# A change to a kernel

A Trainium2 kernel in raw Bass. Each change is traced through the code before it is run; then its result is given, and at the end why.

## The inputs

From the reference program:

~~~python
D_MODEL = 2048
BATCH = 1
SEQ = 512
DEPTH = 1
DEC_BATCH = 8
DEC_SEQ = 4
PAST_LEN = 4096
PAGE_SIZE = 128
D_MIX = D_MODEL
D_GLA = D_MIX // 2
GLA_HEADS = 4
GLA_DK = D_GLA // 2 // GLA_HEADS
GLA_DV = D_GLA // GLA_HEADS
GLA_RANK = 16
GLA_TAU = 16.0
GLA_CHUNK = 64
D_CONV = D_MIX // 4
CONV_W = 3
D_CM = D_MIX // 4
CM_HEADS = 4
CM_HD = D_CM // CM_HEADS
CM_CHUNK = 128
D_FF = ((8 * D_MODEL + 3 * 256 - 1) // (3 * 256)) * 256
EPS = 1e-6
IN_SIZES = (GLA_HEADS * GLA_DK, GLA_HEADS * GLA_DK, D_GLA, D_GLA, GLA_RANK,
            D_CONV, D_CONV, D_CONV, D_CM, D_CM)
D_IN = sum(IN_SIZES)
kernel_name = "hybrid_gla_shortconv_chunkmlp_step"
_drawn_inputs = setup_inputs
def setup_inputs(seed: int = 0) -> dict:
    key = jax.random.key(seed)
    ks = jax.random.split(key, 24)
    nrm = lambda k, s: jax.random.normal(k, s, dtype=jnp.float32)
    return {
        "x_prompt": nrm(ks[0], (BATCH, SEQ, D_MODEL)),
        "x_sample": nrm(ks[1], (DEC_BATCH, DEC_SEQ, D_MODEL)),
        "state_gla": nrm(ks[2], (DEPTH, DEC_BATCH, GLA_HEADS, GLA_DK, GLA_DV)),
        "state_conv": nrm(ks[3], (DEPTH, DEC_BATCH, CONV_W - 1, D_CONV)),
        "norm1_g": 1.0 + 0.05 * nrm(ks[4], (DEPTH, D_MODEL)),
        "w_in": nrm(ks[5], (DEPTH, D_MODEL, D_IN)) * D_MODEL ** -0.5,
        "w_a2": nrm(ks[6], (DEPTH, GLA_RANK, GLA_HEADS * GLA_DK)) * GLA_RANK ** -0.5,
        "b_a": 0.1 * nrm(ks[7], (DEPTH, GLA_HEADS * GLA_DK)),
        "gla_g": 1.0 + 0.05 * nrm(ks[8], (DEPTH, D_GLA)),
        "conv_w": nrm(ks[9], (DEPTH, CONV_W, D_CONV)) * CONV_W ** -0.5,
        "conv_b": 0.01 * nrm(ks[10], (DEPTH, D_CONV)),
        "cm_ln_g": 1.0 + 0.05 * nrm(ks[11], (DEPTH, D_CM)),
        "cm_ln_b": 0.01 * nrm(ks[12], (DEPTH, D_CM)),
        "cm_ws": 0.1 * nrm(ks[13], (DEPTH, CM_HEADS, CM_CHUNK, CM_CHUNK)),
        "cm_bs": 1.0 + 0.1 * nrm(ks[14], (DEPTH, CM_HEADS, CM_CHUNK)),
        "w_out": nrm(ks[15], (DEPTH, D_MIX, D_MODEL)) * D_MIX ** -0.5,
        "norm2_g": 1.0 + 0.05 * nrm(ks[16], (DEPTH, D_MODEL)),
        "w_gate": nrm(ks[17], (DEPTH, D_MODEL, D_FF)) * D_MODEL ** -0.5,
        "w_up": nrm(ks[18], (DEPTH, D_MODEL, D_FF)) * D_MODEL ** -0.5,
        "w_down": nrm(ks[19], (DEPTH, D_FF, D_MODEL)) * D_FF ** -0.5,
        "final_g": 1.0 + 0.05 * nrm(ks[20], (D_MODEL,)),
    }
def setup_inputs(seed=0):
    import zlib
    import numpy as np
    out = dict(_drawn_inputs(seed))
    spreads = {}
    factors = {'gla_g': 3.239, 'conv_b': 8.0, 'cm_ln_b': 5.759, 'cm_bs': 3.194, 'norm2_g': 2.826}
    for name, (base, spread) in spreads.items():
        noise = np.random.default_rng([zlib.crc32(name.encode()), seed]).standard_normal(out[name].shape)
        drawn = base * np.exp(spread * noise) if base else spread * noise
        out[name] = __import__('jax').numpy.asarray(drawn.astype(out[name].dtype))
    for name, factor in factors.items():
        out[name] = (out[name] * factor).astype(out[name].dtype)
    return out
~~~

## The kernel

This version passes the check below. Parts that the changes do not touch are left out, as marked.

~~~python
from contextlib import ExitStack
import concourse.bass as bass
from concourse import mybir
F32 = mybir.dt.float32
F32R = mybir.dt.float32r
I32 = mybir.dt.int32
ALU = mybir.AluOpType
ACT = mybir.ActivationFunctionType
P = 128
D = 2048
KT = D // P
TP = 512
DB, DS = 8, 4
TS = DB * DS
T = TP + TS
QB = P + DS
TH = T // 2
HEADS, DK, DV, RANK = 4, 128, 256, 16
CHUNK = 64
# ... lines 20 to 24 left out
T_Q, T_K, T_CV, T_CU, T_V, T_CONV, T_R, N_IN = 1, 5, 9, 13, 17, 25, 37, 45
HK = KT // 2
CH = HK * P
RING = 4
RAW = 2
C_OUT = 2 * N_IN
C_ST = C_OUT + 2 * KT
NP = 7
PAIRS_H = (3, 3, 4, 4, 4, 4)
PAIR_AT = tuple(sum(PAIRS_H[:c]) for c in range(len(PAIRS_H)))
NCH = len(PAIRS_H)
BATCHES = KT // 4
NS = FT + NCH * BATCHES
HID_FORM = (0, 3, 6, 1, 4, 2, 5)
# ... lines 39 to 45 stand in the diff
B_AT = (19, 21, 23, 25, 27)
KDT_AT = 29
MU_AT, VAR_CM_AT, VVT_AT, ZC_AT = 28, 31, 34, (36, 38)
VT_AT = tuple(37 + 2 * i for i in range(8))
P_AT = (53, 57, 61, 65)
QS_AT = tuple(42 + i for i in range(8))
# ... lines 52 to 54 left out
BLOCKS = tuple((a * TH + at, skip, w) for a in range(2)
               for at, skip, w in ((0, 0, P), (P, 0, P), (TH - P, 3 * P - TH, TH - 2 * P)))
WARM = 14
NV_OUT = 12
# ... lines 59 to 62 left out
def mixer_plan():
    plan = {}
    for kind, places in (("var1", (VAR1_AT,)), ("z", Z_AT), ("b", B_AT), ("kdt", (KDT_AT,)), ("mu", (MU_AT,)),
                         ("var_cm", (VAR_CM_AT,)), ("vvt", (VVT_AT,)), ("zc", ZC_AT), ("vt", VT_AT), ("qs", QS_AT),
                         ("p", P_AT), ("s", S_AT), ("on", ON_AT)):
        for i, c in enumerate(places):
# ... lines 69 to 77 left out
def build(nc, xT, w_alr, w_in, w_out, w_gu, w_d4, w_d3, vecs, wa2, wm, wsbd, bs, s0, cbuf, ident, tri, maskA, maskS,
          bmask, yT, gla_p, gla_s, conv_o, cmv):
    with ExitStack() as ctx:
        def sb(name, shape, dt=F32):
            return ctx.enter_context(nc.sbuf_tensor(name, shape, dt))
        def sem(name):
            return ctx.enter_context(nc.semaphore(name))
# ... lines 85 to 96 left out
        with ExitStack() as late:
            late.enter_context(nc.sbuf_tensor("trunk_head", [P, 9, T], F32))
# ... lines 99 to 101 left out
        with ExitStack() as late:
            sg_hi = late.enter_context(nc.sbuf_tensor("sg_hi", [P, 3, HK, TH], F32R))
            sg_lo = late.enter_context(nc.sbuf_tensor("sg_lo", [P, 3, HK, TH], F32R))
            hst = late.enter_context(nc.sbuf_tensor("hst", [P, 4, T], F32))
            w_22 = late.enter_context(nc.sbuf_tensor("w_22", [P, CH], F32))
            w_12 = late.enter_context(nc.sbuf_tensor("w_12", [P, CH], F32))
# ... lines 108 to 117 left out
        S = sb("S", [P, HEADS, DV])
        with nc.sbuf_tensor("alw", [P, KT, P], F32R) as alw:
# ... lines 120 to 160 left out
        opf_hi, opf_lo = (o[:].rearrange("p k t -> p (k t)").rearrange("p (f k t) -> p f k t", f=4, k=HK)
                          for o in (op_hi, op_lo))
        xg = trf.rearrange("p (i b t) -> p i b t", i=HK, b=4)
        hid = tmp[:].rearrange("p a t -> p (a t)").rearrange("p (b t) -> p b t", b=4)
        hsf = hst[:].rearrange("p m t -> p (m t)")
        up_sb = hsf[:, 0:4 * TH].rearrange("p (q r t) -> p q r t", q=2, r=2)
# ... lines 167 to 174 stand in the diff
            return acc[t % 2][:, :, 0:TH]
        def two(ap):
            return ap.rearrange("p (a t) -> p a t", a=2)
        consts_in = sem("consts_in")
        alr_w_in = sem("alr_w_in")
        mid_in = sem("mid_in")
        x_in = [sem(f"x_in{i}") for i in range(8)]
        w_landed = [sem(f"w_landed{i}") for i in range(RAW)]
        hi_ready = sem("hi_ready")
        lo_ready = sem("lo_ready")
# ... lines 185 to 191 left out
        chunk_done = sem("chunk_done")
        acc_free = sem("acc_free")
# ... lines 194 to 221 left out
        xg_done = sem("xg_done")
        sg_h = sem("sg_h")
        sg_rdy = sem("sg_rdy")
        t_made = sem("t_made")
        t_hi = sem("t_hi")
        t_rdy = sem("t_rdy")
        blk_in = [sem(f"blk_in{i}") for i in range(4)]
        s_made = sem("s_made")
# ... lines 230 to 233 left out
        c_read = sem("c_read")
# ... lines 235 to 256 left out
        def number(piece):
            return order.index(piece) + 1
# ... lines 259 to 262 left out
        def done(n):
            return C_ST + n + 1
        def split(n):
            return C_ST + n - 1
# ... lines 267 to 274 left out
        def _(sp):
            def load(slot, src, c, cols=CH):
                if not isinstance(c, int) or c >= 4:
                    sp.wait_ge(hi_ready, c - 3)
                    sp.wait_ge(lo_ready, c - 3)
# ... lines 280 to 328 left out
            def load_block(s, j):
                if s < FT:
                    src = w_gu[4 * s + j]
                elif pairs_of(s) == 4:
                    src = w_d4[4 * (s - FT - 2 * BATCHES) + j]
                else:
                    src = w_d3[4 * (s - FT) + j]
                if s == 0:
                    if j < 2:
                        sp.wait_ge(hi_ready, C_ST - 3 + j)
                        sp.wait_ge(lo_ready, C_ST - 3 + j)
                elif j % 2:
                    sp.wait_ge(s_made, 4 * s - 1 + j // 2)
                else:
                    sp.wait_ge(lo_ready, split(NP * (s - 1) + 4 + j))
                sp.dma_start((w_11, w_21, w_22[:], w_12[:])[j][:, 0:columns(s)], src).then_inc(blk_in[j], 16)
            def spill_h(i):
                sp.wait_ge(acc_free, N_IN + 2 * i + 2)
                sp.dma_start(h_dram[:, 2 * i:2 * i + 2, :], hst[:, 2 * (i % 2):2 * (i % 2) + 2, :]).then_inc(h_out, 16)
            def spill_hidden(j):
                sp.wait_ge(hf_rdy, j + 1)
                for d, t in zip(hf_dram, (hf_hi, hf_lo)):
                    sp.dma_start(d.rearrange("f p j t -> p f j t")[:, :, j, :], t[:].bitcast(F32)).then_inc(hf_out, 16)
            def load_form(c, p):
                j, h, e = PAIR_AT[c], PAIRS_H[c], 4 * (c % 2)
                for d, t in zip(hf_dram, (form_hi, form_lo)):
                    sp.dma_start(t[p][:, e:e + h, :].bitcast(F32), d[HID_FORM[p], :, j:j + h, :])\
                        .then_inc(form_in[p], 16)
            def load_h(b):
                sp.dma_start(trunk[:, 4 * b:4 * b + 4, :], h_dram[:, 4 * b:4 * b + 4, :]).then_inc(h_in[b], 16)
            sp.wait_ge(stored, 16)
            for i in range(2):
                sp.wait_ge(s0_out[i], 16 * 4)
            for c in range(C_OUT, C_ST):
# ... lines 363 to 370 stand in the diff
            sp.dma_start(conv_o, cst[:]).then_inc(stored, 16)
            for s in range(1, FT):
                for j in (1, 3, 0, 2):
                    load_block(s, j)
                if s % 2 == 0 and s >= 4:
                    spill_hidden(s // 2 - 2)
# ... lines 377 to 379 left out
            for p, j in enumerate((1, 3, 0, None, 2, None, None)):
                if j is not None:
                    load_block(FT, j)
                sp.wait_ge(chunk_done, done(last + p))
                load_form(0, p)
            sp.wait_ge(h_out, 16 * HK)
            load_h(0)
            for s in range(FT + 1, NS):
                for j in (1, 3, 0, 2):
                    load_block(s, j)
# ... lines 390 to 397 left out
                if b and c < NCH - 1:
                    for p in ((0, 1, 2), (3, 4), (5, 6))[b - 1]:
                        if c:
                            sp.wait_ge(chunk_done, done(NP * (FT + BATCHES * c) - NP + p))
                        load_form(c + 1, p)
            for a in (1, 0):
                for k in range(0, KT, 2):
                    made, n = (out_v, k // 2 + 1) if k < NV_OUT else (out_p, (k - NV_OUT) // 2 + 1)
                    sp.wait_ge(made, n + (1 - a) * (NV_OUT if k < NV_OUT else KT - NV_OUT) // 2)
# ... lines 407 to 413 left out
        def _(pool):
# ... lines 415 to 433 left out
            for i, a in enumerate((1, 0)):
# ... lines 435 to 441 left out
        def _(act):
# ... lines 443 to 446 left out
            def load_tables(function):
                chain(nc.scalar.activation(one[:], one[:], function))
            def take():
                act.wait_ge(v_to_a, took.up())
            def split_hi(c, slot):
                act.wait_ge(w_landed[slot % RAW], landed(c, slot))
                if not isinstance(c, int) or c >= 6:
                    act.wait_ge(chunk_done, c - 3)
                nc.scalar.copy(w_hi[:, slot % RING, :], w_raw[:, slot % RAW, :]).then_inc(hi_ready, 1)
            act.wait_ge(zeroed, 1)
            load_tables(ACT.Sqrt)
# ... lines 458 to 460 left out
            nc.scalar.copy(alw[:, :, 0:RANK], al_raw.rearrange("p (k m) -> p k m", k=KT)).then_inc(alr_hi, 1)
# ... lines 462 to 466 left out
            def early(out, src):
                nc.scalar.copy(two(out), src).then_inc(acc_free, 1)
            act.wait_ge(alr_w, 1)
            for k in range(KT):
# ... lines 471 to 473 left out
                if k == HK:
                    split_hi(6, 6)
                    act.wait_ge(chunk_done, 4)
                    early(alr[0:2 * RANK, :], g23[0:2 * RANK, :, 0:TH])
                    early(qT[:, 0, :], accv(1))
            def split_s0_hi(i):
# ... lines 480 to 482 left out
                nc.scalar.copy(s0_hi[:, i % 2, :], S0[:, i % 2, :]).then_inc(s0_split_h, 1)
# ... lines 484 to 489 left out
            def post(kind, i):
                act.wait_ge(inter, number((kind, i)))
                last = None
                if kind == "var1":
                    last = nc.scalar.activation(two(rstd[:]), g01[:, :, 0:TH], ACT.Sqrt, bias=EPS, scale=1.0 / D)
# ... lines 495 to 521 left out
                elif kind == "var_cm":
                    last = nc.scalar.activation(two(lnb), g23[:, :, 0:TH], ACT.Sqrt, bias=EPS, scale=1.0 / (4 * P))
                elif kind == "vvt":
                    act.wait_ge(post_v, parts(V_KINDS, ("var_cm", 0)))
                    act.dma_start(cmv, mix[:, 12:16, TP:T]).then_inc(cmv_out, 16)
                    nc.scalar.copy(vvt[:, 2, :], g[2])
                    last = nc.scalar.copy(vvt[:, 3, :], g[3])
                elif kind == "p":
                    last = nc.scalar.copy(mix[:, 0:8, P * i:P * (i + 1)],
                                          g01[:].rearrange("p a (s t) -> p (a s) t", s=4))
                elif kind == "s":
                    if i == 1:
                        nc.scalar.copy(vs4[0:TS, :], vs)
                        nc.scalar.copy(vs4[2 * TS:3 * TS, :], vs).then_inc(a_to_v, 1)
                        last = nc.scalar.copy(mix[:, 0:8, TP:T], g[0][:, 0:8 * TS].rearrange("p (s t) -> p s t", s=8))
                elif kind == "on":
                    last = nc.scalar.activation(two(orstd), g01[:, :, 0:TH], ACT.Sqrt, bias=EPS, scale=1.0 / DV)
                if last is None:
                    last = act.nop()
# ... lines 541 to 551 left out
            def op_hi_tile(k):
                act.wait_ge(mix_done, 8 if k < 8 else k + 1)
                nc.scalar.copy(op_hi[:, k, :], mix[:, MIX_ORDER[k], :]).then_inc(op_h, 1)
            for c in range(3, C_OUT):
                act.wait_ge(chunk_done, c + 1)
                if c == C_OUT - 1:
                    evac(c // 2)
                    for k in range(HK, KT):
# ... lines 560 to 574 left out
                if c + 2 in QS_AT:
                    split_s0_hi(QS_AT.index(c + 2))
                if c == C_OUT - 2:
                    for k in range(HK):
                        op_hi_tile(k)
            def square(src, n):
                if n >= 2:
                    act.wait_ge(hsq_add, n if n < KT else n + 1)
                nc.scalar.activation(tmp[:, n % 2, :], src, ACT.Square).then_inc(hsq_done, 1)
# ... lines 584 to 599 stand in the diff
                act.wait_ge(c_read, 4 * s + piece + (1 if s < FT else 5))
            def to_sbuf(out, bank, s, ready):
                nc.scalar.copy(out[:, sides(s)], bank[:, sides(s), 0:TH]).then_inc(ready, 1)
            def seed_d(s):
                bank_read(s, C21)
                nc.scalar.copy(pd[:, sides(s), 0:TH], pb[:, sides(s), 0:TH]).then_inc(seeded_d, 1)
            def block_hi(s, idx):
                n = NP * s + idx
                act.wait_ge(chunk_done, done(n - 4))
                if idx == 1 and s >= 1:
                    seed_d(s - 1)
                if idx == 4:
                    bank_read(s, C22)
                    nc.scalar.copy(pb[:, sides(s), 0:TH], pa[:, sides(s), 0:TH]).then_inc(seeded, 1)
                if idx == 5:
                    if s == 0:
                        act.wait_ge(h_out, 16 * HK)
                    bank_read(s, C12)
                    to_sbuf(up_sb[:, :, 1, :], pc, s, p5_out)
                if idx == 6:
                    to_sbuf(up_sb[:, :, 0, :], pb, s, u2_out)
                if idx in (0, 3, 6):
                    act.wait_ge(blk_in[(0, 0, 0, 3, 0, 0, 2)[idx]], 16 * (s + 1))
                else:
                    act.wait_ge(s_made, 4 * s + (0, 1, 2, 0, 3, 4, 0)[idx])
                src = (w_11, w_s[:], w_s[:], w_12[:], w_11, w_s[:], w_22[:])[idx]
                w = columns(s)
                nc.scalar.copy(w_hi[:, (C_ST + n) % RING, 0:w], src[:, 0:w]).then_inc(hi_ready, 1)
# ... lines 628 to 630 left out
            def hidden_single_hi(q):
# ... lines 632 to 634 left out
                nc.scalar.copy(hf_hi[:, 0, :], hid[:, 0, :])
                nc.scalar.copy(hf_hi[:, 1:3, :], hid[:, 2:4, :]).then_inc(hid_h, 1)
            def hidden_t_hi(q):
                act.wait_ge(ht_made, 3 * (q // 2) + 3)
                nc.scalar.copy(hf_hi[:, 3:7, :], hid).then_inc(ht_hi, 1)
            def finish(m):
# ... lines 641 to 643 left out
                square(trunk[:, m, :], KT + m)
                nc.scalar.mul(trunk[:, m, :], trunk[:, m, :], vec[:, V_GF + m:V_GF + m + 1]).then_inc(y_scaled, 1)
            def finish_part(i):
                r, t = PARTS[i]
                act.wait_ge(y_part, i + 1)
                y = rows(BATCHES - 1)[:, :, r, t, :]
                if i < 2:
                    act.wait_ge(hsq_add, 2 * KT - 3 + i)
                nc.scalar.activation(sq4[i], y, ACT.Square).then_inc(part_sq, 1)
                act.wait_ge(part_sq, i + 1)
# ... lines 654 to 683 stand in the diff
                    block_hi(s, idx)
                    if s <= FT:
                        if idx == 0 and s >= 3 and s % 2:
                            hidden_t_hi(s - 2)
                        if idx == 3:
                            silu_gate(s - 1)
# ... lines 690 to 693 left out
                    if s == FT + 2 and idx == 0:
                        load_tables(ACT.Sqrt)
                    if s > TAIL and idx >= 3:
                        finish(4 * (s - 1 - TAIL) + idx - 3)
            act.wait_ge(chunk_done, done(NP * (NS - 1) + 4))
# ... lines 699 to 701 left out
            def column_std(a, n):
                act.wait_ge(var_done, n)
                nc.scalar.activation(colf[:, 3 * a:3 * a + 3], pa[:, a, 0:3], ACT.Sqrt, bias=EPS, scale=1.0 / D)\
# ... lines 705 to 708 left out
            for i, (a, bank) in enumerate(((1, pb), (0, pc))):
                act.wait_ge(factor_psum, 2 * i + 2)
                nc.scalar.copy(rstd[:, a * TH:(a + 1) * TH], bank[:, 1, 0:TH]).then_inc(factor_copy, 1)
        @block.tensor
        def _(pe):
            def products(t, slot, j, k, start, stop, rhs_hi, rhs_lo):
                w_h = w_hi[:, slot % RING, j * P:(j + 1) * P]
                w_l = w_lo[:, slot % RING, j * P:(j + 1) * P]
                for n, (w, x) in enumerate(((w_h, rhs_hi), (w_h, rhs_lo), (w_l, rhs_hi))):
# ... lines 718 to 721 left out
            def chunk(c, slot, t, par, ks, start, stop, rhs_hi=op_hi, rhs_lo=op_lo, ready=None):
                pe.wait_ge(hi_ready, c - 1)
                pe.wait_ge(lo_ready, c - 1)
                if start and not isinstance(t, int) or start and t > 2:
                    pe.wait_ge(acc_free, t - 1)
                for j, k in enumerate(ks):
                    if ready is not None:
                        ready(k)
                    last = products(par, slot, j, k, start and j == 0, stop and j == len(ks) - 1, rhs_hi, rhs_lo)
                last.then_inc(chunk_done, 1)
# ... lines 732 to 735 left out
            for k in range(KT):
                pe.wait_ge(op_rdy, k + 1)
                for n, x in enumerate((op_hi, op_lo)):
                    for a in range(2):
                        mm = nc.tensor.matmul(g23[:, a, 0:TH], alw[:, k, :], x[:, k, a * TH:(a + 1) * TH],
                                              start=(k == 0 and n == 0), stop=(k == KT - 1 and n == 1))
                        if k == KT - 1 and n == 1:
                            mm.then_inc(chunk_done, 1)
                if k % HK == 0:
                    pe.wait_ge(hi_ready, 1 + k // HK)
                    pe.wait_ge(lo_ready, 1 + k // HK)
                mm = products(1, 2 + k // HK, k % HK, k, k == 0, k == KT - 1, op_hi, op_lo)
                if k % HK == HK - 1:
                    mm.then_inc(chunk_done, 1)
# ... lines 750 to 759 left out
            def scores(i):
                for h in range(HEADS):
                    for r in (0, CHUNK):
                        tok = slice(i * P + r, i * P + r + CHUNK)
# ... lines 764 to 767 left out
            def piece(kind, i):
# ... lines 769 to 786 left out
                elif kind == "b":
                    if i == 0:
                        pe.wait_ge(acc_free, T_CV)
# ... lines 790 to 821 left out
                elif kind == "vt":
                    pe.wait_ge(acc_free, T_V + i + 1)
# ... lines 824 to 826 left out
                elif kind == "p":
                    tok = slice(P * i, P * (i + 1))
# ... lines 829 to 840 left out
                elif kind == "qs":
                    h, half = i // 2, i % 2
                    pe.wait_ge(s0_split, i + 1)
                    for b in range(4):
                        for n, x in enumerate((s0_hi, s0_lo)):
# ... lines 846 to 849 left out
                elif kind == "s":
                    for h in range(HEADS) if i < 2 else ():
# ... lines 852 to 854 left out
                        else:
                            for e in range(2):
                                out = g[0][:, (2 * h + e) * TS:(2 * h + e + 1) * TS]
                                cols = slice(h * DV + e * P, h * DV + (e + 1) * P)
# ... lines 859 to 870 left out
            for c in range(3, C_OUT):
                if c > 3:
                    t, half = c // 2, c % 2
                    chunk(c, c, t, t, range(HK * half, HK * (half + 1)), half == 0, half == 1)
                for kind, i in plan.get(c, ()):
                    piece(kind, i)
            def op_ready(base):
                def ready(k):
                    if k % 2 == 0:
                        pe.wait_ge(op_rdy, base + k + 2)
                return ready
            with pe.Fori(0, KT // 2) as i:
                for s in range(4):
                    half = s % 2
                    chunk(i * 4 + (C_OUT + s), C_OUT + s, i * 2 + (N_IN + s // 2), N_IN + s // 2,
                          range(HK * half, HK * (half + 1)), half == 0, half == 1,
                          ready=op_ready(KT) if s < 2 else None)
            banks = (pa, pc, pb, pa, pb, pc, pd)
            def product(c, n, sides, h, e=0, ready=None):
                slot, idx = (C_ST + n) % RING, n % NP
                pe.wait_ge(hi_ready, c - 1)
                pe.wait_ge(lo_ready, c - 1)
                fresh = idx < 2
                for q in sides:
                    out = banks[idx][:, q, 0:TH]
                    at = (q * h if len(sides) > 1 else 0)
                    for j in range(h):
                        if ready is not None:
                            ready(j)
                        w_h = w_hi[:, slot, (at + j) * P:(at + j + 1) * P]
                        w_l = w_lo[:, slot, (at + j) * P:(at + j + 1) * P]
                        x_h, x_l = form_hi[idx][:, e + j, :], form_lo[idx][:, e + j, :]
                        for i, (w, x) in enumerate(((w_h, x_h), (w_h, x_l), (w_l, x_h))):
# ... lines 904 to 906 left out
                last.then_inc(chunk_done, 1)
            def quad(c, n, s, first=False):
                side = (n // NP) % 2
                for idx in range(NP):
                    ready = None
                    if idx == 0:
                        pe.wait_ge(c_read, s * 4 + C11 + 1)
# ... lines 914 to 922 stand in the diff
                        pe.wait_ge(seeded, s + 1)
                    elif idx == 4:
                        pe.wait_ge(u2_out, s + 1)
                    elif idx == 5:
# ... lines 927 to 941 stand in the diff
                                                    start=True, stop=True, skip_group_check=True)
                        last.then_inc(var_done, 1)
                if first:
                    pe.wait_ge(std_done, 1)
            for q in range(4):
                quad(C_ST + NP * q, NP * q, q, first=q == 0)
            with pe.Fori(1, FT // 4) as i:
                for q in range(4):
                    quad(i * (4 * NP) + (C_ST + NP * q), NP * q, i * 4 + q)
            for s in range(FT, NS):
                ch, b = divmod(s - FT, BATCHES)
                for idx in range(NP):
                    if idx == 0:
                        pe.wait_ge(c_read, 4 * s + C11 + 5)
                    elif idx == 1:
                        pe.wait_ge(c_read, 4 * s + C12 + 5)
# ... lines 958 to 967 left out
                    product(C_ST + NP * s + idx, NP * s + idx, (0, 1), PAIRS_H[ch], 4 * (ch % 2))
            def column_sums(a, bufs):
                for n, buf in enumerate(bufs):
                    if a == 0 and n == 1:
                        pe.wait_ge(part_sq, 4)
                    for j in range(3):
                        at = BLOCKS[j][0]
                        last = nc.tensor.matmul(pa[:, a, j:j + 1], buf[:, at:at + P], onesf[:, 0:1],
                                                start=n == 0 and j == 0, stop=n == len(bufs) - 1, skip_group_check=True)
                last.then_inc(var_done, 1)
            def factor(a, bank, side):
                for j in range(3):
                    at, skip, w = BLOCKS[j]
                    last = nc.tensor.matmul(bank[:, side, at + skip:at + skip + w], onesf[:],
# ... lines 982 to 984 left out
            pe.wait_ge(c_read, 4 * NS + 4 + C12 + 1)
# ... lines 986 to 995 left out
        def _(dve):
# ... lines 997 to 1002 left out
            def f32(ap):
                return ap.bitcast(F32)
            def split_lo(c, slot):
                dve.wait_ge(hi_ready, c - 1)
                nc.vector.tensor_tensor(w_lo[:, slot % RING, :], w_raw[:, slot % RAW, :],
                                        f32(w_hi[:, slot % RING, :]), ALU.subtract).then_inc(lo_ready, 1)
            def op_lo_scaled(k, n, gcol):
                dve.wait_ge(op_h, n)
                nc.vector.scalar_tensor_tensor(out=op_lo[:, k, :], in0=trunk[:, k, :], scalar=vec[:, gcol:gcol + 1],
                                               in1=f32(op_hi[:, k, :]), op0=ALU.mult, op1=ALU.subtract)\
                    .then_inc(op_rdy, 1)
            dve.wait_ge(alr_hi, 1)
            nc.vector.tensor_tensor(alw[:, :, RANK:2 * RANK], al_raw.rearrange("p (k m) -> p k m", k=KT),
                                    f32(alw[:, :, 0:RANK]), ALU.subtract).then_inc(alr_w, 1)
# ... lines 1017 to 1020 left out
            for k in range(KT):
# ... lines 1022 to 1027 left out
                if k == HK:
                    split_lo(6, 6)
            def normalised(out, src, rows=P):
                nc.vector.tensor_tensor(out, src[0:rows, :, 0:TH], two(rstd[0:rows, :]), ALU.mult)\
                    .then_inc(acc_free, 1)
            def kd_out(i):
# ... lines 1034 to 1037 left out
                for q in (2, 3):
                    last = nc.vector.tensor_tensor(kd4[q * TS:(q + 1) * TS, :], g[1][0:TS, :], f32(kd4[0:TS, :]),
                                                   ALU.subtract)
# ... lines 1041 to 1043 left out
            def scores_out(i):
                tok = slice(i * P, (i + 1) * P)
# ... lines 1046 to 1054 left out
            def query_blocks(h):
# ... lines 1056 to 1058 left out
                return nc.vector.tensor_tensor(lo, q, f32(hi), ALU.subtract)
            def split_s0_lo(i):
# ... lines 1061 to 1067 left out
                nc.vector.tensor_tensor(s0_lo[:, i % 2, :], S0[:, i % 2, :], f32(s0_hi[:, i % 2, :]), ALU.subtract)\
# ... lines 1069 to 1078 left out
            def post(kind, i):
                dve.wait_ge(inter, number((kind, i)))
                last = None
                if kind == "var1":
                    dve.wait_ge(post_a, parts(A_KINDS, (kind, i)))
                    chain(nc.vector.reciprocal(rstd[:], rstd[:]))
                    dve.wait_ge(acc_free, 3)
# ... lines 1086 to 1088 left out
                elif kind == "z":
                    for j in (range(4) if i == 0 else (4,)):
# ... lines 1091 to 1095 left out
                        last = nc.vector.scalar_tensor_tensor(out=loga[0:rows, j, :], in0=g[j % 4][0:rows, :],
                                                              scalar=0.0, in1=loga[0:rows, j, :],
                                                              op0=ALU.min, op1=ALU.subtract)
                elif kind == "b":
                    w = P if i < 4 else TS
                    n, lc = (2, CHUNK) if i < 4 else (DB, DS)
                    tok = slice(i * P, i * P + w)
# ... lines 1103 to 1110 left out
                    nc.vector.tensor_tensor(x4, b4[:, :, lc - 1:lc].to_broadcast([P, HEADS * n, lc]), x4,
                                            ALU.subtract).then_inc(v_to_a, 1)
# ... lines 1113 to 1120 left out
                    if i < 4:
                        eg, first = heads(ex_g), heads(ex_p)[:, :, 0:CHUNK]
                        chain(nc.vector.tensor_tensor(first, kT[:, :, i * P:i * P + CHUNK], eg[:, :, 0:CHUNK],
                                                      ALU.mult))
                        nc.vector.tensor_tensor(eg[:, :, 0:CHUNK], first, decay(2 * i + 1), ALU.mult)
# ... lines 1126 to 1207 left out
                elif kind == "s":
                    if i == 0:
                        last = nc.vector.copy_predicated(ATs, mS[2 * TS:], g[0][2 * TS:3 * TS, 0:HEADS * TS])
                    elif i == 1:
                        take()
                        for q in (1, 3):
                            last = nc.vector.tensor_tensor(vs4[q * TS:(q + 1) * TS, :], vs, f32(vs4[2 * TS:3 * TS, :]),
                                                           ALU.subtract)
# ... lines 1216 to 1236 left out
                if last is None:
                    last = dve.nop()
# ... lines 1239 to 1261 left out
            def evac(t):
                if t < T_CV:
                    normalised(two((qT if t < T_K else kT)[:, (t - T_Q) % 4, :]), acc[t % 2])
                elif t < T_V:
# ... lines 1266 to 1268 left out
                    dve.wait_ge(acc_free, t + 1)
                    dve.nop().then_inc(v_to_a, 1)
# ... lines 1271 to 1278 left out
                elif t < T_R:
# ... lines 1280 to 1283 left out
                    if part >= 1:
                        dve.wait_ge(acc_free, t + 1)
# ... lines 1286 to 1290 left out
                else:
                    i = t - T_R
                    normalised(two(tmp[:, i % 2, :]), acc[t % 2])
                    dve.wait_ge(acc_free, t + 1)
                    dve.nop().then_inc(v_to_a, 1)
# ... lines 1296 to 1298 left out
            def op_lo_tile(k):
                dve.wait_ge(op_h, KT + k + 1)
                nc.vector.tensor_tensor(op_lo[:, k, :], mix[:, MIX_ORDER[k], :], f32(op_hi[:, k, :]), ALU.subtract)\
                    .then_inc(op_rdy, 1)
            for c in range(3, C_OUT):
                dve.wait_ge(chunk_done, c + 1)
                if c == C_OUT - 1:
                    evac(c // 2)
                    for k in range(HK, KT):
# ... lines 1308 to 1318 left out
                if c + 2 in QS_AT:
                    split_s0_lo(QS_AT.index(c + 2))
                if c == C_OUT - 2:
                    for k in range(HK):
                        op_lo_tile(k)
            def residual(m):
                dve.wait_ge(acc_free, N_IN + m)
                if m % 2 == 0 and m >= 4:
                    dve.wait_ge(h_out, 8 * m - 16)
                nc.vector.tensor_tensor(two(hst[:, m % 4, :]), acc[(N_IN + m) % 2][:, :, 0:TH], two(trunk[:, m, :]),
                                        ALU.add).then_inc(acc_free, 1)
# ... lines 1330 to 1334 left out
            def differences(b, made, at):
                nc.vector.tensor_tensor(b[:, 0:2, :], b[:, 1::2, :], b[:, 0:2, :], ALU.subtract).then_inc(made, 1)
                dve.wait_ge(made, at + 1)
                nc.vector.tensor_tensor(b[:, 3, :], b[:, 3, :], b[:, 0, :], ALU.subtract).then_inc(made, 1)
                dve.wait_ge(made, at + 2)
                nc.vector.tensor_tensor(b[:, 2, :], b[:, 2, :], b[:, 3, :], ALU.subtract).then_inc(made, 1)
            def forms(i):
                dve.wait_ge(xg_done, 2 * i + 2)
                dve.wait_ge(sg_h, i + 1)
                nc.vector.tensor_tensor(sg_lo[:, 0, i, :], xg[:, i, 0, :], f32(sg_hi[:, 0, i, :]), ALU.subtract)
                nc.vector.tensor_tensor(sg_lo[:, 1:3, i, :], xg[:, i, 2:4, :], f32(sg_hi[:, 1:3, i, :]), ALU.subtract)\
# ... lines 1346 to 1355 stand in the diff
                w, slot = columns(s), (C_ST + n) % RING
                dve.wait_ge(hi_ready, split(n))
                nc.vector.tensor_tensor(w_lo[:, slot, 0:w], src[:, 0:w], f32(w_hi[:, slot, 0:w]), ALU.subtract)\
                    .then_inc(lo_ready, 1)
            def sum_block(s, i):
                w = columns(s)
                if i == 0:
                    dve.wait_ge(blk_in[1], 16 * (s + 1))
                    dve.wait_ge(blk_in[2], 16 * (s + 1))
                    if s:
                        dve.wait_ge(lo_ready, split(NP * s - 2))
                    out, x, y, op = w_s, w_21, w_22, ALU.add
                elif i == 1:
                    dve.wait_ge(lo_ready, split(NP * s + 1))
                    out, x, y, op = w_s, w_s, w_11, ALU.subtract
                elif i == 2:
                    out, x, y, op = w_11, w_11, w_21, ALU.subtract
                else:
                    dve.wait_ge(blk_in[3], 16 * (s + 1))
                    dve.wait_ge(lo_ready, split(NP * s + 2))
                    out, x, y, op = w_s, w_12, w_s, ALU.subtract
                nc.vector.tensor_tensor(out[:, 0:w], x[:, 0:w], y[:, 0:w], op).then_inc(s_made, 1)
            def outputs(s, piece):
                q, n, up_q = s % 2, NP * s, up_sb[:, s % 2]
                b = (s - FT) % BATCHES
                dve.wait_ge(chunk_done, done(n + (3, 4, 5, 6)[piece]))
                if s < FT:
                    if piece == C11:
                        if s == 0:
                            dve.wait_ge(h_out, 16 * HK)
# ... lines 1386 to 1389 left out
                        nc.vector.tensor_tensor(gate[:, 0:TH], pa[:, q, 0:TH], rstd[:, 0:TH], ALU.mult)\
                            .then_inc(c_read, 1)
                    elif piece == C22:
                        dve.wait_ge(p5_out, s + 1)
                        dve.wait_ge(seeded_d, s + 1)
                        nc.vector.tensor_tensor(up[:, TH:T], pb[:, q, 0:TH], up_q[:, 1, :], ALU.add)\
                            .then_inc(c_read, 1)
                    elif piece == C12:
                        dve.wait_ge(u2_out, s + 1)
                        nc.vector.tensor_tensor(gate[:, TH:T], pc[:, q, 0:TH], up_q[:, 0, :], ALU.add)\
                            .then_inc(c_read, 1)
                        dve.wait_ge(c_read, 8 + 4 * s + C12 + 1)
# ... lines 1402 to 1404 left out
                    else:
                        nc.vector.tensor_tensor(up[:, 0:TH], pd[:, q, 0:TH], rstd[:, 0:TH], ALU.mult)\
                            .then_inc(c_read, 1)
                    return
                y = rows(b)
                if piece == C11:
                    if s < FT + BATCHES:
                        dve.wait_ge(h_in[b], 16)
                    nc.vector.tensor_tensor(y[:, :, 0, 0, :], y[:, :, 0, 0, :], pa[:, :, 0:TH], ALU.add)\
                        .then_inc(c_read, 1)
                elif piece == C22:
# ... lines 1416 to 1419 left out
                    nc.vector.tensor_tensor(y[:, :, 1, 1, :], y[:, :, 1, 1, :], pb[:, :, 0:TH], ALU.add)\
                        .then_inc(c_read, 1)
                elif piece == C12:
                    nc.vector.tensor_tensor(y[:, :, 0, 1, :], y[:, :, 0, 1, :], pc[:, :, 0:TH], ALU.add)\
                        .then_inc(c_read, 1)
                else:
                    nc.vector.tensor_tensor(y[:, :, 1, 0, :], y[:, :, 1, 0, :], pd[:, :, 0:TH], ALU.add)\
                        .then_inc(c_read, 1)
                    if TAIL <= s < NS - 1:
                        dve.wait_ge(c_read, 8 + 4 * s + C21 + 1)
                        dve.nop().then_inc(y_done, 1)
                if s == NS - 1:
                    dve.wait_ge(c_read, 8 + 4 * s + piece + 1)
                    dve.nop().then_inc(y_part, 1)
# ... lines 1434 to 1437 left out
            def hidden_forms(q):
                dve.wait_ge(hid_h, q // 2 + 1)
                nc.vector.tensor_tensor(hf_lo[:, 0, :], hid[:, 0, :], f32(hf_hi[:, 0, :]), ALU.subtract)
                chain(nc.vector.tensor_tensor(hf_lo[:, 1:3, :], hid[:, 2:4, :], f32(hf_hi[:, 1:3, :]), ALU.subtract))
                differences(hid, ht_made, 3 * (q // 2))
            def hidden_t_lo(q):
                dve.wait_ge(ht_hi, q // 2 + 1)
                nc.vector.tensor_tensor(hf_lo[:, 3:7, :], hid, f32(hf_hi[:, 3:7, :]), ALU.subtract).then_inc(hf_rdy, 1)
            dve.wait_ge(acc_free, N_IN)
            nc.vector.memset(rstd[:], 0.0).then_inc(hsq_add, 1)
            dve.wait_ge(x_back, 16 * 4)
            dve.wait_ge(stored, 16)
            for i in range(2):
                dve.wait_ge(s0_out[i], 16 * 4)
            for c in range(C_OUT, C_ST):
# ... lines 1453 to 1460 stand in the diff
                    if c + 4 == C_ST:
                        sum_block(0, 0)
                    block_lo(0, c + 4 - C_ST)
# ... lines 1464 to 1483 stand in the diff
                        outputs(s - 1, C11)
                    if idx == 1:
# ... lines 1486 to 1497 stand in the diff
                    if idx == 3:
                        sum_block(s, 3)
                    if idx == 4 and s <= FT:
                        hidden(s - 1)
                    if idx == 5 and s <= FT and s % 2 == 0:
# ... lines 1503 to 1521 left out
            dve.nop().then_inc(part_add, 4)
            outputs(NS - 1, C21)
            def diagonal(a, n):
                js = slice(3 * a, 3 * a + 3)
# ... lines 1526 to 1548 left out
def kernel(**inputs):
# ... lines 1550 to 1560 left out
    parts, at = [], 0
    for n in (HEADS * DK, HEADS * DK, HEADS * DV, HEADS * DV, RANK, 512, 512, 512, 512, 512):
        parts.append(w[:, at:at + n])
        at += n
# ... lines 1565 to 1622 left out
~~~

## The check

Each version is built for the chip and then run in the instruction-level simulator with its race detector on. The run must end, and the outputs must be finite and agree with the reference within bounds. A version can fail by a data race, a semaphore race, a deadlock, NaN or inf, wrong values, a read of memory that it has not written, or a refusal by the build. The simulator fills memory that was never written with NaN and refuses most reads of bytes that still belong to an earlier tile. The race detector takes semaphore waits and drains, with what follows from them, as order. Queue order serves between TensorE's matmuls and transposes, except in the row-tile case below; on another engine it does not order a compute instruction's write after an earlier compute instruction's read, whatever the distance. It also counts as data races, when nothing orders them, two engines on one PSUM bank and 32-partition quadrant, reads included; two matmuls from different row tiles of one tiling mode into one bank and quadrant; and two Pool instructions in which different Q7 cores both read or both write the same 16 partitions, the cores being counted from each operand's start partition. A wait on an engine's compute instruction covers its earlier compute instructions. Most reads of SBUF or PSUM bytes last written under another tensor's name are refused, padding included.

## Change 1, to the kernel above

~~~diff
--- before.py
+++ after.py
@@ -39,7 +39,8 @@
 TAIL = NS - BATCHES
 C11, C22, C12, C21 = range(4)
 PARTS = ((0, 0), (1, 1), (0, 1), (1, 0))
-T_AT = (1, 2, 4, 6)
+T_OF = (0, 3, 1, 2)
+T_LAST = HK - 1
 MIX_ORDER = list(range(HK, KT)) + list(range(HK))
 VAR1_AT = 6
 Z_AT = (8, 11)
@@ -167,8 +168,8 @@
         gu = hsf[:, 4 * TH:].rearrange("p (g t) -> p g t", g=2)
         gate, up = gu[:, 0, :], gu[:, 1, :]
         sq4 = [b.rearrange("p (q t) -> p q t", q=2) for b in (tmp[:, 0, :], tmp[:, 1, :], gate, up)]
-        form_hi = (sg_hi[:, 0], opf_hi[:, 0], opf_hi[:, 3], sg_hi[:, 1], opf_hi[:, 1], sg_hi[:, 2], opf_hi[:, 2])
-        form_lo = (sg_lo[:, 0], opf_lo[:, 0], opf_lo[:, 3], sg_lo[:, 1], opf_lo[:, 1], sg_lo[:, 2], opf_lo[:, 2])
+        form_hi = (sg_hi[:, 0], opf_hi[:, 0], opf_hi[:, 1], sg_hi[:, 1], opf_hi[:, 2], sg_hi[:, 2], opf_hi[:, 3])
+        form_lo = (sg_lo[:, 0], opf_lo[:, 0], opf_lo[:, 1], sg_lo[:, 1], opf_lo[:, 2], sg_lo[:, 2], opf_lo[:, 3])
         h_dram = nc.dram_tensor("h_dram", (P, KT, T), F32).ap()
         hf_dram = [nc.dram_tensor(f"hf_dram{i}", (NP, P, FT // 2, TH), F32).ap() for i in range(2)]
         def accv(t):
@@ -363,8 +364,10 @@
                 load(c, w_out[c - C_OUT], c)
                 if c >= C_OUT + 10 and (c - C_OUT - 10) % 4 == 0:
                     spill_h((c - C_OUT - 10) // 4)
-            for j in (1, 2, 0, 3):
-                load_block(0, j)
+                if c in (C_ST - 4, C_ST - 3):
+                    load_block(0, c - C_ST + 6)
+            load_block(0, 0)
+            load_block(0, 1)
             spill_h(6)
             spill_h(7)
             sp.wait_ge(mix_done, 8)
@@ -584,16 +587,21 @@
             def residual_out(m):
                 act.wait_ge(acc_free, N_IN + m + 1)
                 nc.scalar.mul(trunk[:, m, :], hst[:, m % 4, :], vec[:, V_G2 + m:V_G2 + m + 1]).then_inc(xg_done, 1)
-                square(hst[:, m % 4, :], m)
+                if m < KT - 1:
+                    square(hst[:, m % 4, :], m)
             def single_hi(i):
                 act.wait_ge(xg_done, 2 * i + 2)
                 nc.scalar.copy(sg_hi[:, 0, i, :], xg[:, i, 0, :])
                 nc.scalar.copy(sg_hi[:, 1:3, i, :], xg[:, i, 2:4, :]).then_inc(sg_h, 1)
-            def form_t_hi(f, n):
-                if n == 0:
-                    act.wait_ge(chunk_done, C_ST)
-                    act.wait_ge(t_made, 3 * HK)
-                nc.scalar.copy(opf_hi[:, f], xg[:, :, f, :]).then_inc(t_hi, 1)
+            def last_single_hi(i):
+                act.wait_ge(xg_done, KT - 1 + i)
+                b = slice(0, 1) if i == 0 else slice(1, 3)
+                t = slice(0, 1) if i == 0 else slice(2, 4)
+                nc.scalar.copy(sg_hi[:, b, T_LAST, :], xg[:, T_LAST, t, :]).then_inc(sg_h, 1)
+            def form_t_hi(f, at, end, made):
+                act.wait_ge(chunk_done, C_ST - 1 if f < 2 else C_ST)
+                act.wait_ge(t_made, made)
+                nc.scalar.copy(opf_hi[:, f, at:end], xg[:, at:end, T_OF[f], :]).then_inc(t_hi, 1)
             def sides(s):
                 return slice(s % 2, s % 2 + 1) if s < FT else slice(0, 2)
             def bank_read(s, piece):
@@ -654,30 +662,38 @@
                 for q in range(2):
                     m = KT - 4 + 2 * q + r
                     nc.scalar.mul(y[:, q, :], y[:, q, :], vec[:, V_GF + m:V_GF + m + 1]).then_inc(y_scaled, 1)
+            load_tables(ACT.Sqrt)
             for c in range(C_OUT, C_ST):
                 act.wait_ge(chunk_done, c + 1)
                 i, s = divmod(c - C_OUT, 4)
+                if c == C_ST - 2:
+                    form_t_hi(0, 0, HK, 3 * T_LAST + 1)
                 if s % 2:
                     residual_out(2 * i + s // 2)
+                if c == C_ST - 1:
+                    last_single_hi(1)
                 if c + 4 < C_ST:
                     split_hi(c + 4, c + 4)
                 else:
                     block_hi(0, c + 4 - C_ST)
                 if s == 0 and i:
                     single_hi(i - 1)
-            single_hi(HK - 1)
-            form_t_hi(0, 0)
-            form_t_hi(3, 1)
+                if c == C_ST - 3:
+                    last_single_hi(0)
+                if c == C_ST - 2:
+                    form_t_hi(1, 0, T_LAST, 3 * T_LAST)
+            form_t_hi(1, T_LAST, HK, 3 * T_LAST + 3)
             block_hi(0, 4)
-            form_t_hi(2, 2)
-            form_t_hi(1, 3)
+            square(hst[:, 3, :], KT - 1)
+            form_t_hi(2, 0, HK, 3 * HK + 1)
             block_hi(0, 5)
-            block_hi(0, 6)
             act.wait_ge(var_done, 1)
             for a, t in enumerate((pc, pd)):
                 last = nc.scalar.activation(rstd[:, a * TH:(a + 1) * TH], t[:, 1, 0:TH], ACT.Sqrt, bias=EPS,
                                             scale=1.0 / D)
             last.then_inc(std_done, 1)
+            form_t_hi(3, 0, HK, 3 * HK + 1)
+            block_hi(0, 6)
             load_tables(ACT.Silu)
             for s in range(1, NS):
                 for idx in range(NP):
@@ -914,9 +930,9 @@
                         if first:
                             def ready(j):
                                 if j == 0:
-                                    pe.wait_ge(sg_rdy, HK - 1)
-                                if j == HK - 1:
-                                    pe.wait_ge(sg_rdy, HK)
+                                    pe.wait_ge(sg_rdy, T_LAST)
+                                if j == T_LAST:
+                                    pe.wait_ge(sg_rdy, T_LAST + 1)
                     elif idx == 1:
                         pe.wait_ge(c_read, s * 4 + C12 + 1)
                     elif idx == 2:
@@ -927,15 +943,27 @@
                         pe.wait_ge(p5_out, s + 1)
                     elif idx == 6:
                         pe.wait_ge(seeded_d, s + 1)
-                    if first and idx in T_AT:
-                        pe.wait_ge(t_rdy, T_AT.index(idx) + 1)
+                    if first and idx == 1:
+                        pe.wait_ge(t_rdy, 1)
+                    if first and idx == 2:
+                        def ready(j):
+                            if j == 0:
+                                pe.wait_ge(t_rdy, 2)
+                            if j == T_LAST:
+                                pe.wait_ge(t_rdy, 3)
+                    if first and idx in (3, 5):
+                        pe.wait_ge(sg_rdy, T_LAST + 2)
+                    if first and idx == 4:
+                        pe.wait_ge(t_rdy, 4)
+                    if first and idx == 6:
+                        pe.wait_ge(t_rdy, 5)
                     if first and idx == 0:
                         pe.wait_ge(hi_ready, C_ST - 1)
                         pe.wait_ge(sg_rdy, 1)
                         nc.tensor.matmul(pd[:, 0, 0:TH], w_hi[:, C_ST % RING, 0:P], form_hi[0][:, 0, :], start=True,
                                          stop=True, skip_group_check=True)
                     product(c + idx, n + idx, (side,), HK, ready=ready)
-                    if first and idx == 4:
+                    if first and idx == 2:
                         pe.wait_ge(hsq_add, KT + 1)
                         for a, t in enumerate((pc, pd)):
                             last = nc.tensor.matmul(t[:, 1, 0:TH], onesf[:], rstd[:, a * TH:(a + 1) * TH],
@@ -1346,10 +1374,22 @@
                     .then_inc(sg_rdy, 1)
                 dve.wait_ge(sg_rdy, i + 1)
                 differences(xg[:, i], t_made, 3 * i)
-            def form_t_lo(f, n):
-                dve.wait_ge(t_hi, n + 1)
-                nc.vector.tensor_tensor(opf_lo[:, f], xg[:, :, f, :], f32(opf_hi[:, f]), ALU.subtract)\
-                    .then_inc(t_rdy, 1)
+            def last_single_lo(i):
+                b = slice(0, 1) if i == 0 else slice(1, 3)
+                t = slice(0, 1) if i == 0 else slice(2, 4)
+                dve.wait_ge(xg_done, KT - 1 + i)
+                dve.wait_ge(sg_h, T_LAST + 1 + i)
+                nc.vector.tensor_tensor(sg_lo[:, b, T_LAST, :], xg[:, T_LAST, t, :], f32(sg_hi[:, b, T_LAST, :]),
+                                        ALU.subtract).then_inc(sg_rdy, 1)
+                dve.wait_ge(sg_rdy, T_LAST + 1 + i)
+            def last_difference(out, x, y, n):
+                b = xg[:, T_LAST]
+                nc.vector.tensor_tensor(b[:, out, :], b[:, x, :], b[:, y, :], ALU.subtract).then_inc(t_made, 1)
+                dve.wait_ge(t_made, 3 * T_LAST + n)
+            def form_t_lo(f, at, end, n):
+                dve.wait_ge(t_hi, n)
+                nc.vector.tensor_tensor(opf_lo[:, f, at:end], xg[:, at:end, T_OF[f], :], f32(opf_hi[:, f, at:end]),
+                                        ALU.subtract).then_inc(t_rdy, 1)
             def block_lo(s, idx):
                 n = NP * s + idx
                 src = (w_11, w_s[:], w_s[:], w_12[:], w_11, w_s[:], w_22[:])[idx]
@@ -1453,8 +1493,15 @@
                 dve.wait_ge(chunk_done, c + 1)
                 i, s = divmod(c - C_OUT, 4)
                 m = 2 * i + s // 2
+                if c == C_ST - 2:
+                    form_t_lo(0, 0, HK, 1)
                 if s % 2:
                     residual(m)
+                if m == KT - 2 and s % 2:
+                    dve.wait_ge(acc_free, N_IN + KT - 1)
+                    dve.nop().then_inc(c_read, 1)
+                if c == C_ST - 1:
+                    break
                 if c + 4 < C_ST:
                     split_lo(c + 4, c + 4)
                 else:
@@ -1464,20 +1511,33 @@
                     if c + 4 == C_ST + 1:
                         sum_block(0, 1)
                         sum_block(0, 2)
-                    if c + 4 == C_ST + 3:
+                    if c + 4 == C_ST + 2:
                         sum_block(0, 3)
+                if s == 1 and i:
+                    forms(i - 1)
+                if c == C_ST - 3:
+                    last_single_lo(0)
+                    last_difference(0, 1, 0, 1)
                 if s % 2 == 0 and m:
                     add_square(m - 1)
-                if s == 2 and i:
-                    forms(i - 1)
+                if c == C_ST - 2:
+                    form_t_lo(1, 0, T_LAST, 2)
             dve.wait_ge(acc_free, N_IN + KT)
-            dve.nop().then_inc(c_read, 8)
-            forms(HK - 1)
-            for n, f in enumerate((0, 3, 2, 1)):
-                form_t_lo(f, n)
+            dve.nop().then_inc(c_read, 7)
+            last_single_lo(1)
+            last_difference(1, 3, 1, 2)
+            last_difference(3, 3, 0, 3)
+            last_difference(2, 3, 2, 4)
+            form_t_lo(1, T_LAST, HK, 3)
+            block_lo(0, 3)
+            block_lo(0, 4)
             add_square(KT - 1)
-            for idx in (4, 5, 6):
-                block_lo(0, idx)
+            form_t_lo(2, 0, HK, 4)
+            block_lo(0, 5)
+            form_t_lo(3, 0, HK, 5)
+            block_lo(0, 6)
+            block_lo(1, 0)
+            sum_block(1, 0)
             for s in range(1, NS):
                 for idx in range(NP):
                     if idx == 0:
@@ -1486,12 +1546,14 @@
                         outputs(s - 1, C12)
                     if idx == 2:
                         outputs(s - 1, C21)
-                    block_lo(s, idx)
+                    if s > 1 or idx:
+                        block_lo(s, idx)
                     if idx == 0:
                         if s >= 3 and s % 2 and s <= FT + 1:
                             hidden_t_lo(s - 2)
                         outputs(s - 1, C22)
-                        sum_block(s, 0)
+                        if s > 1:
+                            sum_block(s, 0)
                     if idx == 1:
                         sum_block(s, 1)
                         sum_block(s, 2)
~~~

### Trace

1. The hunks in order.
- `T_AT` becomes `T_OF = (0, 3, 1, 2)` and `T_LAST = 7`.
- `form_hi`/`form_lo` reindex the `opf` quarters.
- SP loads blocks 2 and 3 of step 0 inside the output loop, then 0 and 1.
- ACT: row 15's square moves, `last_single_hi` and `form_t_hi(f, at, end, made)` are new, and the loop and its tail are reordered (`sg_h`, `t_hi`, `hi_ready`).
- PE: new `t_rdy`/`sg_rdy` waits; the variance matmuls move to idx 2.
- DVE: `last_single_lo`, `last_difference` and a sliced `form_t_lo` are new.
- DVE: `c_read` is raised 1 then 7, and `block_lo(1, 0)` and `sum_block(1, 0)` are hoisted.

2. Numbers: N_IN = 45, C_OUT = 90, C_ST = 122, HK = 8, TH = 272. `xg[:, 7]` is trunk rows 14 (blocks 0, 1) and 15 (blocks 2, 3).

3. Form mapping: does each product keep its form? Before, idx 1, 2, 4, 6 read blocks 0, 3, 1, 2. Now they read quarters 0, 1, 2, 3, filled from `T_OF[f]` = 0, 3, 1, 2. The operands are the same. `load_form` goes through the same tuples, so it agrees too.

4. Overwriting `op_hi`/`op_lo`: quarter f covers rows 4f to 4f+3. Chunk 120 (even half) is the last reader of rows 0–7. `form_t_hi` waits `C_ST - 1` = 121 for f < 2, which is chunk 120's completion, and 122 otherwise. `form_t_lo` follows through `t_hi`. Closed.

5. SP: `load_block(0, 2)` is issued at c = 118 and `load_block(0, 3)` at 119. Then j = 0 waits hi/lo 119 and j = 1 waits 120. The split of chunk 121 is done at c = 117 and brings both counts to 120, so DVE's `sum_block(0, 0)` at c = 118, which needs blocks 1 and 2, is fed. Spills 0–5 are issued by c = 120 ahead of those loads. `residual(14)` needs `h_out` 8·14−16 = 96 = 6·16, which they supply. No cycle here.

6. Counts of the singles. `single_hi(0..6)` gives `sg_h` 7; `last_single_hi(0)` at c = 119 gives 8, and (1) at c = 121 gives 9. Their `xg_done` waits are 15 and 16, met by `residual_out(14)` and `(15)`. DVE's `forms(0..6)` run at s == 1, the last at c = 119, giving `sg_rdy` 7. `last_single_lo` waits `sg_h` 8 and 9 and raises `sg_rdy` to 8 and 9. PE waits 7 then 8 in idx 0, and 9 for idx 3 and 5, whose operands are `sg[1]` and `sg[2]`. These match.

7. Counts of the differences. Seven calls give `t_made` 21, and the four `last_difference` calls give 22 to 25. Form 0 waits 22. Form 1's first part waits 21 and reads only rows 0–6; its last part waits 24, after block 3 is made. Forms 2 and 3 wait 25. `t_hi` runs 1–5 in the order 0, 1a, 1b, 2, 3, as do the DVE waits. PE's `t_rdy` waits are 1, then 2 and 3, then 4, then 5. ACT has read the untransformed blocks before DVE overwrites them, since DVE waits `sg_h` first. Closed.

8. Tail order: can it hang? `block_hi(0, 4)` needs idx 0 done. PE idx 0 needs `c_read` 1, `sg_rdy` 8 and hi/lo 121, none of which wait for it. `block_hi(0, 5)` needs idx 1, fed by `t_rdy` 1. Row 15's square waits `hsq_add` 15: the memset plus the adds for rows 0–13. `add_square(15)` then makes 17 = `KT + 1`. The variance matmuls after idx 2 raise `var_done`, and ACT goes on to `block_hi(0, 6)`, whose `u2_out` releases idx 4. `block_hi(1, 0)` needs idx 3 done; no visible wait of idx 3 depends on a later DVE output.

9. Hoisted DVE work: `block_lo(1, 0)` needs load (1, 0), which waits `split(4)`. `sum_block(1, 0)` needs loads 1 and 2, which wait `s_made` 3 and `split(6)`. All are made earlier by `block_lo(0, 4)`, `sum_block(0, 2)` and `block_lo(0, 6)`. `w_s` was last read by idx 5, and `split(5)` is waited. Closed.

10. PSUM: `c_read` 1 comes after `residual(14)` (acc[59 % 2] = acc[1]). It admits idx 0 into `pa` and the extra matmul into `pd`, while `residual(15)` may still read acc[0]. Which banks `pa`, `pd` and `acc` name stands in left-out lines, so no fault can be charged. The other product waits need `c_read` 3 or more, which comes only after both residuals. The variance outputs use side 1 of `pc`/`pd` and the step-0 products side 0.

11. The values of the differences: do the four split calls equal `differences`? The original gives b0 = b1 − b0, b1 = b3 − b1, b3 = b3 − b0, b2 = b2 − b3. The last line is `nc.vector.tensor_tensor(b[:, 2, :], b[:, 2, :], b[:, 3, :], ALU.subtract)`.
The new helper computes `b[:, x, :]` minus `b[:, y, :]`. Calls (0, 1, 0), (1, 3, 1) and (3, 3, 0) give b1 − b0, b3 − b1 and b3 − b0, as before.
`last_difference(2, 3, 2, 4)` gives b2 = b3 − b2, the negative of the original.

12. Is the sign undone anywhere? `form_t_hi(3, 0, HK, ...)` copies `xg[:, 0:8, 2, :]` without scaling, and `form_t_lo(3, ...)` subtracts that copy. Rows 0–6 still come from `forms`, so they carry b2 − b3; row 7 alone carries the opposite sign. Product idx 6 sums all eight j with one weight block `w_22` into `pd`. No sign belongs to j = 7, and no uniform sign could be absorbed elsewhere.

13. Effect: the quarter is filled once and used by all FT gate/up steps before the hidden forms replace it. One eighth of idx 6's contraction enters reversed in `pd`, which `outputs` reads for `up[:, 0:TH]`. Half the tokens get finite but wrong gate or up values in every step. That is far beyond rounding and flows through `w_down` to `yT`.

14. Weighing: the visible waits and counts close, with no cycle or unordered access proven. The bank naming in step 10 stays unseen. The reversed subtraction is certain on every schedule, and produces neither NaN nor an unwritten read. The forecast is a run that ends with wrong values.

Verdict before the run: it gives wrong values (chance of passing: 4 in 100).

### Result

The version failed with a data race.

~~~text
RaceCondition: Single-core race (core 0)
WRITE(w_12) without proper synchronization with prior op READ(w_12) which is Activation instruction #309, but this WRITE is only synchronized with Activation instructions through #306. The current op is SDMA packets on HWDGE queue of SP (qSPDynamicHW) engines 0,1,2,3,4,5,6,7,8,9,10,11,12,13,14,15 (#183 on engine 0).
Prior Instruction I-2159 : ACT TensorCopy wait:S[blk_in3]>=16 out=[dt.float32r@w_hi_set+1024:[[4096, 128], [1, 1024]]] in=[dt.float32@w_12_set:[[1024, 128], [1, 1024]]]  update:S[hi_ready]++1
Current Instruction I-517 :  SP DMACopy wait:S[s_made]>=4 out=[dt.float32@w_12_set:[[1024, 128], [1, 1024]]] in=[dt.float32@w_gu_set+917504:[[1024, 128], [1, 1024]]] queue=qSPDynamicHW mode=Copy oob_is_err=True cce_op=AluOpType.bypass single_packet=False ant_dge_precooked=True  update:S[blk_in3]+=16
~~~

## Trying a fix

The SP load with `s_made` >= 4 is `load_block(1, 3)`; it overwrites `w_12` while `block_hi(0, 3)`, the copy gated by `blk_in3` >= 16 (Activation #309), may still read it. The wait covers only #306. Previously `sum_block(0, 3)` followed `block_lo(0, 3)`, which waits for that copy. The change moved the sum to `C_ST + 2` and left `block_lo(0, 3)` in the tail, so count 4 covers neither split's read. Later steps keep the safe order. SP needs `lo_ready` at `split(3)` = 122 + 3 - 1 = 124 as well; `block_lo(0, 3)` waits for `hi_ready` 124, so one wait covers both reads and the sum stays early. Separately, steps 11 and 12 hold: `last_difference(2, 3, 2, 4)` reverses block 2, so its operands are exchanged.

~~~diff
--- before.py
+++ after.py
@@ -341,4 +341,6 @@
                 elif j % 2:
                     sp.wait_ge(s_made, 4 * s - 1 + j // 2)
+                    if s == 1 and j == 3:
+                        sp.wait_ge(lo_ready, split(3))
                 else:
                     sp.wait_ge(lo_ready, split(NP * (s - 1) + 4 + j))
@@ -1528,5 +1530,5 @@
             last_difference(1, 3, 1, 2)
             last_difference(3, 3, 0, 3)
-            last_difference(2, 3, 2, 4)
+            last_difference(2, 2, 3, 4)
             form_t_lo(1, T_LAST, HK, 3)
             block_lo(0, 3)
~~~

The new wait orders the `w_12` load after both split reads, and `s_made` 4 still orders it after the sum. `block_lo(0, 3)` needs only the step 0 load of block 3 and SP spills issued earlier, and the next load, block 0, already waits for the later `split(4)`, so no cycle appears. Exchanging operands restores b2 - b3 without touching a count. The main remaining risk is a hidden race in the reordered tail, above all `pa` or `pd` against the last residual's bank. Chance of passing: 83 in 100.

The patched version passed the check.

The run confirms that the two hunks together pass; neither was tested alone, and nothing ran on a chip. The `lo_ready` wait cures the race, giving up only the unsafe early reload of `w_12`. The exchanged operands restore b2 - b3. The feared bank race did not appear. The forecast's "needs only the step 0 load of block 3 and SP spills issued earlier" is false: `block_lo(0, 3)` also waits for ACT's `hi_ready` and follows the single, difference and form work.

## Why change 1 failed

The deciding rule, from the code, is that a DMA overwriting a buffer must wait for the compute instructions that last read it. `block_lo(0, 3)` standing before `sum_block(0, 3)` supplied that. For the sign, a split helper must keep operand order: row 7 enters the same sum as rows 0–6.

A chip would be exposed too: the Trainium skill's architecture page says engines synchronize only through semaphores. Old high parts could meet new weights.

The trace in hindsight. Step 9 went wrong. It checked the loads of step 1 for j = 0, 1 and 2 and closed with "`w_s` was last read by idx 5, and `split(5)` is waited. Closed.", but never took j = 3. It asked whether the hoisted DVE work was fed, and not what the moved `sum_block(0, 3)` had released. Step 1 listed neither the move from `C_ST + 3` to `C_ST + 2` nor that of `block_lo(0, 3)` past it. Setting `sp.wait_ge(s_made, 4 * s - 1 + j // 2)` beside the new order shows the gap. Step 14's "the visible waits and counts close" is false for the same reason, and its forecast of a run that ends with wrong values missed the race.

The sign fault of steps 11 to 13 is real in the code, and the patched version does not have it. The race stopped the run first; the wrong values alone were not run.

To carry over. When an instruction whose semaphore releases a buffer to a DMA is moved earlier, list every reader of that buffer and check that each still precedes the increment or is covered by another wait before the DMA; here one `s_made` count had silently stood for `block_lo(0, 3)` as well.
